# A change to a kernel

A Trainium2 kernel in Tile. Each change is traced through the code before it is run; then its result is given, and at the end why.

## The inputs

From the reference program:

~~~python
D_MODEL = 1024
BATCH = 1
SEQ = 512
DEPTH = 1
CHUNK = 128
SGU_WIDTH = D_MODEL
SGU_GROUPS = 4
SGU_GROUP_DIM = SGU_WIDTH // SGU_GROUPS
RET_HEADS = 4
RET_QK_DIM = 256
RET_V_DIM = 256
RET_WIDTH = RET_HEADS * RET_V_DIM
D_FF = 2816
ROPE_BASE = 10000.0
NORM_EPS = 1e-6
IN_WIDTHS = (SGU_WIDTH, SGU_WIDTH, RET_HEADS * RET_QK_DIM, RET_HEADS * RET_QK_DIM,
             RET_WIDTH, RET_WIDTH, D_MODEL, D_MODEL)
IN_WIDTH = sum(IN_WIDTHS)
kernel_name = "hybrid_sgu_retention_macaron_block"
_drawn_inputs = setup_inputs
def setup_inputs(seed: int = 0) -> dict:
    key = jax.random.key(seed)
    ks = jax.random.split(key, 24)
    L, D = DEPTH, D_MODEL
    def nrm(k, shape, scale):
        return jax.random.normal(k, shape, jnp.float32) * scale
    base_logit = jnp.log(2.0 ** (5.0 + jnp.arange(RET_HEADS, dtype=jnp.float32)) - 1.0)
    return {
        "x": nrm(ks[0], (BATCH, SEQ, D), 1.0),
        "ffn1_norm": 1.0 + nrm(ks[1], (L, D), 0.02),
        "ffn1_w_gate": nrm(ks[2], (L, D, D_FF), D ** -0.5),
        "ffn1_w_up": nrm(ks[3], (L, D, D_FF), D ** -0.5),
        "ffn1_w_down": nrm(ks[4], (L, D_FF, D), D_FF ** -0.5),
        "mix_norm": 1.0 + nrm(ks[5], (L, D), 0.02),
        "w_in": nrm(ks[6], (L, D, IN_WIDTH), D ** -0.5),
        "b_in": nrm(ks[7], (L, IN_WIDTH), 0.02),
        "sgu_norm_g": 1.0 + nrm(ks[8], (L, SGU_WIDTH), 0.02),
        "sgu_norm_b": nrm(ks[9], (L, SGU_WIDTH), 0.02),
        "sgu_w_s": nrm(ks[10], (L, SGU_GROUPS, CHUNK, CHUNK), CHUNK ** -0.5),
        "sgu_b_s": 1.0 + nrm(ks[11], (L, SGU_GROUPS, CHUNK), 0.1),
        "ret_decay_logit": jnp.broadcast_to(base_logit, (L, 2, RET_HEADS)) + nrm(ks[12], (L, 2, RET_HEADS), 0.05),
        "w_branch_a": nrm(ks[13], (L, SGU_WIDTH, D), SGU_WIDTH ** -0.5),
        "w_branch_b": nrm(ks[14], (L, RET_WIDTH, D), RET_WIDTH ** -0.5),
        "w_out": nrm(ks[15], (L, D, D), D ** -0.5),
        "ffn2_norm": 1.0 + nrm(ks[16], (L, D), 0.02),
        "ffn2_w_gate": nrm(ks[17], (L, D, D_FF), D ** -0.5),
        "ffn2_w_up": nrm(ks[18], (L, D, D_FF), D ** -0.5),
        "ffn2_w_down": nrm(ks[19], (L, D_FF, D), D_FF ** -0.5),
        "final_norm": 1.0 + nrm(ks[20], (D,), 0.02),
    }
def setup_inputs(seed=0):
    import zlib
    import numpy as np
    out = dict(_drawn_inputs(seed))
    spreads = {}
    factors = {'ffn1_norm': 5.317,
     'mix_norm': 3.243,
     'b_in': 3.532,
     'sgu_norm_g': 71.14,
     'sgu_norm_b': 65.517,
     'ffn2_norm': 31.209,
     'final_norm': 25.865,
     'sgu_b_s': 12.9,
     'ret_decay_logit': 4.048}
    for name, (base, spread) in spreads.items():
        noise = np.random.default_rng([zlib.crc32(name.encode()), seed]).standard_normal(out[name].shape)
        drawn = base * np.exp(spread * noise) if base else spread * noise
        out[name] = __import__('jax').numpy.asarray(drawn.astype(out[name].dtype))
    for name, factor in factors.items():
        out[name] = (out[name] * factor).astype(out[name].dtype)
    return out
~~~

## The kernel

This version passes the check below. Parts that the changes do not touch are left out, as marked.

~~~python
from contextlib import ExitStack
import numpy as np
import concourse.bass as bass
import concourse.tile as tile
from concourse import mybir
from concourse._compat import with_exitstack
F32 = mybir.dt.float32
F32R = mybir.dt.float32r
BF16 = mybir.dt.bfloat16
AF = mybir.ActivationFunctionType
ALU = mybir.AluOpType
P = 128
WARM = 9
S = 512
D = 1024
KT = D // P
DFF = 2816
NF = DFF // P
HEADS = 4
NT = S // P
CHUNK = 128
GROUPS = 4
EPS = 1e-6
# ... lines 24 to 35 stand in the diff
    sc = ctx.enter_context(tc.tile_pool(name="sc", bufs=6))
    sm = ctx.enter_context(tc.tile_pool(name="sm", bufs=2))
    const = ctx.enter_context(tc.tile_pool(name="const", bufs=1))
    ps = ctx.enter_context(tc.tile_pool(name="ps", bufs=8, space=bass.MemoryType.PSUM))
    dram = ctx.enter_context(tc.tile_pool(name="dram", bufs=1, space=bass.MemoryType.DRAM))
    def A(name, dt=F32R):
        return act.tile([P, S], dt, tag="act", name=name)
    def T(name):
        return sc.tile([P, S], F32, tag="t", name=name)
    def PS(name):
        return ps.tile([P, S], F32, tag="ps", name=name)
    cols = const.tile([P, C_N], F32, name="cols")
    ones = const.tile([P, P], F32, name="ones")
# ... lines 49 to 51 left out
    ident = const.tile([P, P], F32, name="ident")
# ... lines 53 to 55 left out
    neghalf = const.tile([P, NT], F32, name="neghalf")
    nc.vector.memset(neghalf, -0.5)
    def split(src, name, lo_pool=None):
        hi = A(name + "_hi")
        nc.scalar.copy(hi, src)
        lo = A(name + "_lo") if lo_pool is None else lo_pool.tile([P, S], F32R, tag="lo", name=name + "_lo")
        nc.vector.tensor_tensor(out=lo, in0=src, in1=hi.bitcast(F32), op=ALU.subtract)
        return hi, lo
    def load_w(w, k0, nk, c0, nc_, name):
        raw = wp.tile([P, nk, nc_], F32, tag="raw", name=name + "_raw")
        nc.sync.dma_start(
            out=raw, in_=w[k0 * P:(k0 + nk) * P, c0:c0 + nc_].rearrange("(k p) c -> p k c", p=P))
        hi = wp.tile([P, nk, nc_], F32R, tag="whi", name=name + "_whi")
        nc.scalar.copy(hi, raw)
        lo = wp.tile([P, nk, nc_], F32R, tag="wlo", name=name + "_wlo")
        nc.vector.tensor_tensor(out=lo, in0=raw, in1=hi.bitcast(F32), op=ALU.subtract)
        return hi, lo
    def mm3(o, lhi, llo, rhi, rlo, first, last):
        nc.tensor.matmul(o, lhi, rhi, start=first, stop=False)
        nc.tensor.matmul(o, lhi, rlo, start=False, stop=False)
        nc.tensor.matmul(o, llo, rhi, start=False, stop=last)
    def proj(o, wt, j, acts, first=True, last=True):
        whi, wlo = wt
        n = len(acts)
        for k, (hi, lo) in enumerate(acts):
            mm3(o, whi[:, k, j * P:(j + 1) * P], wlo[:, k, j * P:(j + 1) * P], hi, lo,
                first and k == 0, last and k == n - 1)
    class Norm:
        def __init__(self, name):
            self.name, self.acc = name, None
        def add(self, src):
            sq = T(self.name + "_sq")
            self.ins = [nc.scalar.activation(sq, src, AF.Square).ins]
            if self.acc is not None:
                self.ins.append(nc.vector.tensor_tensor(out=sq, in0=sq, in1=self.acc, op=ALU.add).ins)
            self.acc = sq
        def behind(self):
            stack = ExitStack()
            for ins in self.ins:
                stack.enter_context(tc.issue_after(ins))
            return stack
        def stats(self, n):
            pt = PS(self.name + "_pss")
            pv = pt[:, 0:2 * NT].rearrange("p (j two) -> p j two", two=2)
            for j in range(NT):
                nc.tensor.matmul(pv[:, j, :], self.acc[:, j * P:(j + 1) * P], ones[:, 0:2], start=True, stop=True)
            var = sm.tile([P, NT], F32, tag="var", name=self.name + "_var")
            nc.vector.tensor_scalar(out=var, in0=pv[:, :, 0], scalar1=1.0 / n, scalar2=EPS, op0=ALU.mult, op1=ALU.add)
            tok = sm.tile([P, NT], F32, tag="tok", name=self.name + "_tok")
            nc.gpsimd.tensor_tensor(out=tok, in0=var, in1=neghalf, op=ALU.pow)
            tok_hi = sm.tile([P, NT], F32R, tag="tok_hi", name=self.name + "_tok_hi")
            nc.vector.tensor_copy(tok_hi, tok)
            tok_lo = sm.tile([P, NT], F32, tag="tok_lo", name=self.name + "_tok_lo")
            nc.vector.tensor_tensor(out=tok_lo, in0=tok, in1=tok_hi.bitcast(F32), op=ALU.subtract)
            self.diag = []
            for part, t in (("hi", tok_hi.bitcast(F32)), ("lo", tok_lo)):
                dg = A(self.name + "_diag_" + part)
                nc.vector.tensor_tensor(
                    out=dg.rearrange("p (j i) -> p j i", i=P),
                    in0=ident.unsqueeze(1).broadcast_to([P, NT, P]),
                    in1=t.unsqueeze(2).broadcast_to([P, NT, P]), op=ALU.mult)
                self.diag.append(dg)
            return tok
        def spread(self):
            pb = PS(self.name + "_pbc")
            nc.tensor.matmul(pb, ones_r, self.diag[0], start=True, stop=False)
            nc.tensor.matmul(pb, ones_r, self.diag[1], start=False, stop=True)
            return pb
        def spread_sb(self):
            bc = A(self.name + "_bc", F32)
            nc.scalar.copy(bc, self.spread())
            return bc
    def scaled_split(x, col, name):
        g = cols[:, col:col + 1]
        hi = A(name + "_hi")
        nc.scalar.activation(hi, x, AF.Copy, scale=g)
        lo = A(name + "_lo")
# ... lines 133 to 204 stand in the diff
            if p == 6 and aside is not None:
# ... lines 206 to 247 stand in the diff
    sin = hp.tile([P, S], F32, name="sin")
    bvr = hp.tile([P, D], F32, name="bvr")
    E = [hp.tile([P, EW], F32, name=f"E{hd}") for hd in range(HEADS)]
    def tables():
        with tc.issue_after(started[0]), tc.issue_after(started[1]), tc.issue_after(started[2]):
            nc.sync.dma_start(out=cos, in_=cos_d)
            nc.sync.dma_start(out=sin, in_=sin_d)
            nc.sync.dma_start(out=bvr, in_=rows_d[:, R_BVR:R_BVR + D].partition_broadcast(P))
            dec = hp.tile([P, 8], F32, name="dec")
            nc.sync.dma_start(out=dec, in_=rows_d[:, R_DEC:R_DEC + 8].partition_broadcast(P))
            lg = hp.tile([P, 8], F32, name="lg")
# ... lines 259 to 261 left out
            pl = hp.tile([P, 8], F32, name="lg_p")
# ... lines 263 to 269 left out
            for n in range(17, 1, -2):
                nc.vector.scalar_tensor_tensor(out=pl, in0=pl, scalar=1.0 / n, in1=s2, op0=ALU.add, op1=ALU.mult)
            nc.vector.scalar_tensor_tensor(out=pl, in0=pl, scalar=1.0, in1=s1, op0=ALU.add, op1=ALU.mult)
            nc.vector.tensor_scalar(out=lg, in0=dec, scalar1=0.0, scalar2=None, op0=ALU.min)
            nc.vector.scalar_tensor_tensor(out=lg, in0=pl, scalar=-2.0, in1=lg, op0=ALU.mult, op1=ALU.add)
            dd = wp.tile([P, 2, EW], F32, tag="raw", name="dd")
            dlt, dneg = dd[:, 0, :], dd[:, 1, :]
            nc.gpsimd.iota(dlt, pattern=[[1, EW]], base=-3 * P, channel_multiplier=-1, allow_small_or_imprecise_dtypes=True)
            nc.vector.tensor_scalar(out=dneg, in0=dlt, scalar1=-1.0, scalar2=0.0, op0=ALU.mult, op1=ALU.max)
            nc.vector.tensor_scalar(out=dlt, in0=dlt, scalar1=0.0, scalar2=None, op0=ALU.max)
            for hd in range(HEADS):
                t = E[hd]
# ... lines 282 to 291 stand in the diff
            k = k0 + i
            hi, lo = h2[k][0][:, j * P:(j + 1) * P], h2[k][1][:, j * P:(j + 1) * P]
            mm3(o, hi, lo, whi[:, i, :], wlo[:, i, :], first and i == 0, last and i == nk - 1)
    def tok_block(col, name, between=None):
        pv = [PS(name) for _ in range(NT)]
        for half in range(2):
            wt = load_w(w_in, 4 * half, 4, col, 512, f"{name}{half}")
            for j in range(NT):
                tok_proj(pv[j], wt, 0, 4, j, 4 * half, half == 0, half == 1)
            if half == 0 and between is not None:
# ... lines 302 to 337 stand in the diff
                c1, c2, op = (cos, sin, ALU.subtract) if j == 0 else (sin, cos, ALU.add)
                q1 = T(name + "c")
                nc.vector.scalar_tensor_tensor(out=q1, in0=tt[0], scalar=b1, in1=c1, op0=ALU.add, op1=ALU.mult)
                q2 = T(name + "s")
                nc.vector.scalar_tensor_tensor(out=q2, in0=tt[1], scalar=b2, in1=c2, op0=ALU.add, op1=ALU.mult)
                nc.vector.tensor_tensor(out=q1, in0=q1, in1=q2, op=op)
                res.append(split(q1, name))
            return res
        def scores(hd, q, k):
            pt = []
            for m in range(NT):
                po = PS("psc")
                ms = slice(m * P, (m + 1) * P)
# ... lines 351 to 354 left out
                nc.vector.scalar_tensor_tensor(out=t, in0=po, scalar=1.0 / 16, in1=E[hd][:, o:o + S],
                                               op0=ALU.mult, op1=ALU.mult)
                pt.append(split(t, "pt"))
            return pt
        def gate_r(hd, st=None):
            col = OFF_G + 256 * hd
            wt = load_w(w_in, 0, KT, col, 256, f"g{hd}")
            res = []
            for j in range(2):
                pg = PS("pg")
                proj(pg, wt, j, h2)
# ... lines 366 to 373 stand in the diff
            hv = 256 * (hd % 2)
            nrm = Norm("nr")
            pr = []
            for d in range(2):
                po = PS("pr")
                vs = slice(hv + P * d, hv + P * d + P)
                for m in range(NT):
                    mm3(po, v[m][0][:, vs], v[m][1][:, vs], pt[m][0], pt[m][1], m == 0, m == NT - 1)
                nrm.add(po)
                pr.append(po)
            return nrm, pr, g
        def r_out(st):
            nrm, pr, g = st
            rbc = nrm.spread_sb()
            for d in range(2):
                t = T("rt")
# ... lines 390 to 410 stand in the diff
                v = v_pair(hd // 2)
            pt = scores(hd, q, k)
            if hd > 0:
                st[0].stats(256)
            g = gate_r(hd, st)
        del q, k
    with ExitStack() as sctx:
        gp = sctx.enter_context(tc.tile_pool(name="gp", bufs=1))
        ws = gp.tile([P, GROUPS, CHUNK], F32, name="ws")
        nc.sync.dma_start(out=ws, in_=ws_d)
        rows = {}
        for nm, off, n in (("bv", R_BV, D), ("bs", R_BS, 512)):
            t = gp.tile([P, n], F32, name=nm)
            nc.sync.dma_start(out=t, in_=rows_d[:, off:off + n].partition_broadcast(P))
            rows[nm] = t
        vv = [[None, None] for _ in range(NT)]
        stats = gp.tile([P, NT, 2, nc.vector.BN_STATS_DIM], F32, name="stats")
        for half in range(2):
            pv = tok_block(OFF_V + 512 * half, "pva", (lambda: last_st[0].stats(256)) if half == 1 else None)
            if half == 0:
                last_st = pv_mm(HEADS - 1, v, pt, g)
                del v, pt, g
            else:
# ... lines 434 to 442 stand in the diff
        sg = gp.tile([P, D], F32, name="sg")
        nc.sync.dma_start(out=sg, in_=rows_d[:, R_SG:R_SG + D].partition_broadcast(P))
        sb = gp.tile([P, D], F32, name="sb")
        nc.sync.dma_start(out=sb, in_=rows_d[:, R_SB:R_SB + D].partition_broadcast(P))
        mv = gp.tile([P, NT, 2], F32, name="mv")
        for j in range(NT):
            nc.vector.bn_aggr(out=mv[:, j, :], in_=stats[:, j])
        vr = gp.tile([P, NT], F32, name="vr")
        nc.vector.tensor_scalar(out=vr, in0=mv[:, :, 1], scalar1=EPS, scalar2=None, op0=ALU.add)
        nc.gpsimd.tensor_tensor(out=vr, in0=vr, in1=neghalf, op=ALU.pow)
        def v_norm(half):
            hs = slice(512 * half, 512 * half + 512)
            for j in range(NT):
                t = vv[j][half]
                nc.vector.tensor_scalar(out=t, in0=t, scalar1=mv[:, j, 0:1], scalar2=vr[:, j:j + 1],
                                        op0=ALU.subtract, op1=ALU.mult)
                nc.vector.tensor_tensor(out=t, in0=t, in1=sg[:, hs], op=ALU.mult)
                nc.vector.tensor_tensor(out=t, in0=t, in1=sb[:, hs], op=ALU.add)
        us = {}
        def u_pair(p):
            wt = load_w(w_in, 0, KT, OFF_U + 256 * p, 256, f"u{p}")
            for j in range(2):
                i = 2 * p + j
# ... lines 466 to 473 stand in the diff
                i = 2 * p + j
                g_ = i // 2
                po = PS("psg")
                for n in range(NT):
                    nc.tensor.matmul(po[:, n * CHUNK:(n + 1) * CHUNK],
                                     vv[n][i // 4][:, (i % 4) * P:(i % 4 + 1) * P], ws[:, g_, :],
                                     start=True, stop=True)
                t = T("st")
                nc.vector.tensor_tensor(
                    out=t.rearrange("p (n c) -> p n c", c=CHUNK),
                    in0=po.rearrange("p (n c) -> p n c", c=CHUNK),
# ... lines 485 to 495 left out
        u_pair(3)
        s_pair(2)
        s_pair(3)
    mix = []
    for mp in range(4):
        tga = load_w(w_in, 0, KT, OFF_GA + 256 * mp, 256, f"ga{mp}")
        tgb = load_w(w_in, 0, KT, OFF_GB + 256 * mp, 256, f"gb{mp}")
        gates = []
        for off, wt in ((OFF_GA, tga), (OFF_GB, tgb)):
            for j in range(2):
# ... lines 506 to 513 stand in the diff
        for j in range(2):
            pa = PS("pa")
            proj(pa, ta, j, a)
            nc.vector.tensor_tensor(out=gates[j], in0=pa, in1=gates[j], op=ALU.mult)
        tb = load_w(wb, 0, KT, 256 * mp, 256, f"wb{mp}")
        for j in range(2):
            pb = PS("pb")
            proj(pb, tb, j, r)
            nc.vector.tensor_tensor(out=gates[2 + j], in0=pb, in1=gates[2 + j], op=ALU.mult)
# ... lines 523 to 624 stand in the diff
    ang = (np.arange(S, dtype=np.float32)[:, None] * theta[None, :]).astype(np.float32)
    return np.ascontiguousarray(np.cos(ang).T), np.ascontiguousarray(np.sin(ang).T)
def kernel(x, ffn1_norm, ffn1_w_gate, ffn1_w_up, ffn1_w_down, mix_norm, w_in, b_in,
           sgu_norm_g, sgu_norm_b, sgu_w_s, sgu_b_s, ret_decay_logit,
           w_branch_a, w_branch_b, w_out, ffn2_norm, ffn2_w_gate, ffn2_w_up, ffn2_w_down,
           final_norm):
    import concourse.bacc as bacc
    from concourse.bass_utils import run_bass_kernel_spmd as run
    c = np.ascontiguousarray
    def col(v):
# ... lines 635 to 656 stand in the diff
~~~

## The check

Each version is built for the chip and then run in the instruction-level simulator with its race detector on. The run must end, and the outputs must be finite and agree with the reference within bounds. A version can fail by a data race, a semaphore race, a deadlock, NaN or inf, wrong values, a read of memory that it has not written, or a refusal by the build. The simulator fills memory that was never written with NaN and refuses most reads of bytes that still belong to an earlier tile. Tile gives a tile its slot at its first write; tiles of one tag take their slots in the order in which the code first writes them, while other ready work may be reordered; a deadlock over slots is found when the kernel is built.

## Change 1, to the kernel above

~~~diff
--- before.py
+++ after.py
@@ -24,12 +24,12 @@
 ENGINES = {mybir.EngineType.PE, mybir.EngineType.SP, mybir.EngineType.Activation, mybir.EngineType.DVE, mybir.EngineType.Pool}
 EW = S + 3 * P
 OFF_U, OFF_V, OFF_Q, OFF_K, OFF_VR, OFF_G, OFF_GA, OFF_GB = (i * 1024 for i in range(8))
-C_G1, C_GM, C_G2, C_GF, C_B = 0, 8, 16, 24, 32
-C_N = 96
-R_BV, R_BVR, R_SG, R_SB, R_BS, R_DEC = 0, 1024, 2048, 3072, 4096, 4608
-R_N = 4616
+C_G1, C_GM, C_G2, C_B = 0, 8, 16, 24
+C_N = 88
+R_BV, R_BVR, R_SG, R_SB, R_BS, R_DEC, R_GF = 0, 1024, 2048, 3072, 4096, 4608, 4616
+R_N = 5640
 @with_exitstack
-def block_kernel(ctx, tc, xT, wg1, wu1, wd1, w_in, wa, wb, wo, wg2, wu2, wd2, cols_d, rows_d, ws_d, cos_d, sin_d, out):
+def block_kernel(ctx, tc, xT, xr, wg1, wu1, wd1, w_in, wa, wb, wo, wg2, wu2, wd2, cols_d, rows_d, ws_d, cos_d, sin_d, out):
     nc = tc.nc
     act = ctx.enter_context(tc.tile_pool(name="act", bufs=60))
     wp = ctx.enter_context(tc.tile_pool(name="wp", bufs=2))
@@ -133,72 +133,129 @@
         nc.vector.scalar_tensor_tensor(out=lo, in0=x, scalar=g, in1=hi.bitcast(F32), op0=ALU.mult, op1=ALU.subtract)
         return hi, lo
     started = []
-    def ffn(tag, x, h, norm, wg, wu, wd, on_x, first=None, last=None, last_weights=None, aside=None):
+    GT = NT // 2
+    GS = S // 2
+    class TokNorm:
+        def __init__(self, name, x):
+            self.name, self.x, self.xn = name, x, {}
+            self.ss = sm.tile([P, NT, 2], F32, tag="ss", name=name + "_ss")
+            self.tok = sm.tile([P, NT], F32, tag="tok", name=name + "_tok")
+        def add(self, j, half):
+            junk = T(self.name + "_sq")
+            nc.scalar.activation(junk, self.x[j][half], AF.Square, accum_out=self.ss[:, j, half:half + 1])
+        def stats(self, j0, n):
+            js = slice(j0, j0 + n)
+            var = sm.tile([P, NT], F32, tag="var", name=self.name + "_var")[:, 0:n]
+            nc.vector.tensor_tensor(out=var, in0=self.ss[:, js, 0], in1=self.ss[:, js, 1], op=ALU.add)
+            nc.vector.tensor_scalar(out=var, in0=var, scalar1=1.0 / D, scalar2=EPS, op0=ALU.mult, op1=ALU.add)
+            nc.gpsimd.tensor_tensor(out=self.tok[:, js], in0=var, in1=neghalf[:, 0:n], op=ALU.pow)
+        def scale(self, j0, n):
+            for half in range(2):
+                for j in range(j0, j0 + n):
+                    t = T(self.name + "_xn")
+                    nc.scalar.activation(t, self.x[j][half], AF.Copy, scale=self.tok[:, j:j + 1])
+                    self.xn[j, half] = t
+        def turn(self, g, col, h):
+            gs = slice(g * GS, (g + 1) * GS)
+            for mp in range(KT // 2):
+                pt = PS(self.name + "_pt")
+                for i in range(2):
+                    m = 2 * mp + i
+                    for jj in range(GT):
+                        nc.tensor.transpose(pt[:, (i * GT + jj) * P:(i * GT + jj + 1) * P],
+                                            self.xn[g * GT + jj, m // 4][:, (m % 4) * P:(m % 4 + 1) * P], ident)
+                for i in range(2):
+                    m = 2 * mp + i
+                    if g == 0:
+                        h.append((A(self.name + "_h_hi"), A(self.name + "_h_lo")))
+                    hi, lo = h[m]
+                    src = pt[:, i * GS:(i + 1) * GS]
+                    gm = cols[:, col + m:col + m + 1]
+                    nc.scalar.activation(hi[:, gs], src, AF.Copy, scale=gm)
+                    nc.vector.scalar_tensor_tensor(out=lo[:, gs], in0=src, scalar=gm, in1=hi[:, gs].bitcast(F32),
+                                                   op0=ALU.mult, op1=ALU.subtract)
+    def proj_group(o, wt, j, acts, g):
+        gs = slice(g * GS, (g + 1) * GS)
+        whi, wlo = wt
+        n = len(acts)
+        for k, (hi, lo) in enumerate(acts):
+            mm3(o[:, gs], whi[:, k, j * P:(j + 1) * P], wlo[:, k, j * P:(j + 1) * P], hi[:, gs], lo[:, gs],
+                k == 0, k == n - 1)
+    CHUNKS = [(0, 8), (8, 8), (16, 6)]
+    def ffn(tag, x, h, norm, wg, wu, wd, first, end, aside=None):
         bc = None
         hidden = {}
-        chunks = [(0, 8), (8, 8), (16, 6)]
         def weights(p):
             wgt = load_w(wg, 0, KT, p * 256, 256, f"{tag}g{p}")
-            with norm.behind() if p == 0 else ExitStack():
-                return wgt, load_w(wu, 0, KT, p * 256, 256, f"{tag}u{p}")
+            return wgt, load_w(wu, 0, KT, p * 256, 256, f"{tag}u{p}")
         def gate_up(p, wt):
             nonlocal bc
             pss = []
             for j in range(2):
                 pg = PS(f"{tag}pg")
                 proj(pg, wt[0], j, h)
-                if bc is None and j == 0:
+                if norm is not None and bc is None and j == 0:
                     norm.stats(D)
                 pu = PS(f"{tag}pu")
                 proj(pu, wt[1], j, h)
                 pss.append((pg, pu))
-                if bc is None:
+                if norm is not None and bc is None:
                     bc = norm.spread_sb()
             return pss
         def evacuate(p, pss):
             for j, (pg, pu) in enumerate(pss):
                 tgt = T(f"{tag}tg")
-                nc.vector.tensor_tensor(out=tgt, in0=pg, in1=bc, op=ALU.mult)
-                nc.scalar.activation(tgt, tgt, AF.Silu)
                 tut = T(f"{tag}tu")
-                nc.vector.tensor_tensor(out=tut, in0=pu, in1=bc, op=ALU.mult)
-                nc.vector.tensor_tensor(out=tut, in0=tut, in1=tgt, op=ALU.mult)
+                if norm is None:
+                    nc.scalar.activation(tgt, pg, AF.Silu)
+                    nc.vector.tensor_tensor(out=tut, in0=pu, in1=tgt, op=ALU.mult)
+                else:
+                    nc.vector.tensor_tensor(out=tgt, in0=pg, in1=bc, op=ALU.mult)
+                    nc.scalar.activation(tgt, tgt, AF.Silu)
+                    nc.vector.tensor_tensor(out=tut, in0=pu, in1=bc, op=ALU.mult)
+                    nc.vector.tensor_tensor(out=tut, in0=tut, in1=tgt, op=ALU.mult)
                 hidden[2 * p + j] = split(tut, f"{tag}hid")
         def down(c):
-            f0, nf = chunks[c]
+            f0, nf = CHUNKS[c]
             acts = [hidden.pop(f0 + i) for i in range(nf)]
-            for mp in range(4):
-                wt = load_w(wd, f0, nf, mp * 256, 256, f"{tag}d{c}_{mp}")
-                pd = [PS(f"{tag}pd") for _ in range(2)]
-                for j in range(2):
-                    proj(pd[j], wt, j, acts[:-2], last=False)
-                for j in range(2):
-                    whi, wlo = wt
-                    for i, (hi, lo) in enumerate(acts[-2:]):
-                        k = nf - 2 + i
-                        mm3(pd[j], whi[:, k, j * P:(j + 1) * P], wlo[:, k, j * P:(j + 1) * P], hi, lo, False, i == 1)
-                for j in range(2):
-                    m = 2 * mp + j
-                    nc.vector.scalar_tensor_tensor(out=x[m], in0=pd[j], scalar=0.5, in1=x[m], op0=ALU.mult, op1=ALU.add)
-                    if c == len(chunks) - 1:
-                        on_x(m)
-        p0 = 0
-        if first is not None:
-            with tc.manual_schedule(engines=ENGINES):
-                pss0 = first([(PS(f"{tag}pg"), PS(f"{tag}pu")) for _ in range(2)])
-                wt = weights(1)
-                for k in range(KT):
-                    norm.add(x[k])
-                pss = gate_up(1, wt)
-                for eng in (mybir.EngineType.SP, mybir.EngineType.Activation, mybir.EngineType.DVE):
-                    started.append([i for i in nc.cur_bb.bb.instructions if i.engine == eng][-1])
-            evacuate(0, pss0)
-            evacuate(1, pss)
-            p0 = 2
+            hf = nf // 2
+            for half in range(2):
+                pd = [PS(f"{tag}pd") for _ in range(NT)]
+                for kh in range(2):
+                    whi, wlo = load_w(wd, f0 + hf * kh, hf, 512 * half, 512, f"{tag}d{c}_{half}{kh}")
+                    for j in range(NT):
+                        js = slice(j * P, (j + 1) * P)
+                        for i in range(hf):
+                            hi, lo = acts[hf * kh + i]
+                            mm3(pd[j], hi[:, js], lo[:, js], whi[:, i, :], wlo[:, i, :],
+                                kh == 0 and i == 0, kh == 1 and i == hf - 1)
+                for j in range(NT):
+                    nc.vector.scalar_tensor_tensor(out=x[j][half], in0=pd[j], scalar=0.5, in1=x[j][half],
+                                                   op0=ALU.mult, op1=ALU.add)
+        def last_weights():
+            f0, nf = CHUNKS[2]
+            w = {}
+            for half in range(2):
+                for k0 in range(0, nf, 3):
+                    raw = wp.tile([P, 3, 512], F32, tag="raw", name="last_raw")
+                    nc.sync.dma_start(
+                        out=raw, in_=wd[(f0 + k0) * P:(f0 + k0 + 3) * P, 512 * half:512 * half + 512].rearrange(
+                            "(k p) c -> p k c", p=P))
+                    for i in range(3):
+                        w[half, k0 + i] = split(raw[:, i, :], "last")
+            return w
+        def last_part(w, acts, j, half):
+            js = slice(j * P, (j + 1) * P)
+            po = PS(f"{tag}pl")
+            nf = len(acts)
+            for k in range(nf):
+                mm3(po, acts[k][0][:, js], acts[k][1][:, js], *w[half, k], k == 0, k == nf - 1)
+            nc.vector.scalar_tensor_tensor(out=x[j][half], in0=po, scalar=0.5, in1=x[j][half], op0=ALU.mult, op1=ALU.add)
+        p0 = first(weights, gate_up, evacuate)
         for p in range(p0, NF // 2):
             wt = weights(p)
-            if last is not None and p == NF // 2 - 1:
-                last_w = last_weights(wd, *chunks[2])
+            if p == NF // 2 - 1:
+                last_w = last_weights()
             evacuate(p, gate_up(p, wt))
             if p == 4:
                 down(0)
@@ -206,42 +263,54 @@
                 aside()
             if p == 8:
                 down(1)
-        if last is None:
-            down(2)
-        else:
-            f0, nf = chunks[2]
-            last(last_w, [hidden.pop(f0 + i) for i in range(nf)])
-    x = [A(f"x{k}", F32) for k in range(KT)]
+        del h[:]
+        acts = [hidden.pop(CHUNKS[2][0] + i) for i in range(CHUNKS[2][1])]
+        end(lambda j, half: last_part(last_w, acts, j, half))
+    xf = [A(f"xf{k}", F32) for k in range(KT)]
+    x = None
     h = []
     norm = Norm("n1")
-    def first(pss):
-        warm = T("warm")
-        nc.vector.memset(warm[:, 0:S // 2], 0.0)
-        nc.scalar.activation(neghalf, neghalf, AF.Silu)
-        nc.vector.memset(neghalf, -0.5)
-        pw = PS("warm")
-        for _ in range(WARM):
-            nc.tensor.matmul(pw, warm[:, 0:P // 2].bitcast(BF16), warm[:, 0:S // 2].bitcast(BF16), start=True, stop=True)
-        for k in range(KT):
-            nc.sync.dma_start(out=x[k], in_=xT[k * P:(k + 1) * P, :])
-            if k == 0:
-                nc.sync.dma_start(out=cols, in_=cols_d)
-            raw = A("first_raw", F32)
-            for i, w in enumerate((wg1, wu1)):
-                nc.sync.dma_start(out=raw[:, 256 * i:256 * (i + 1)], in_=w[k * P:(k + 1) * P, 0:256])
-            h.append(scaled_split(x[k], C_G1 + k, "h1"))
-            whi, wlo = split(raw, "first")
-            for j in range(2):
-                for i in range(2):
-                    js = slice(256 * i + j * P, 256 * i + (j + 1) * P)
-                    mm3(pss[j][i], whi[:, js], wlo[:, js], *h[k], k == 0, k == KT - 1)
-        return pss
-    h2, norm2 = [], Norm("n2")
-    x_dram = dram.tile([D, S], F32, name="x_dram")
-    def on_x1(m):
-        h2.append(scaled_split(x[m], C_GM + m, "h2"))
-        norm2.add(x[m])
-        nc.sync.dma_start(out=x_dram[m * P:(m + 1) * P, :], in_=x[m])
+    def load_x(src):
+        t = [[A(f"x{j}{half}", F32) for half in range(2)] for j in range(NT)]
+        for j in range(NT):
+            for half in range(2):
+                nc.sync.dma_start(out=t[j][half], in_=src[j * P:(j + 1) * P, 512 * half:512 * half + 512])
+        return t
+    def first1(weights, gate_up, evacuate):
+        with tc.manual_schedule(engines=ENGINES):
+            pss = [(PS("apg"), PS("apu")) for _ in range(2)]
+            warm = T("warm")
+            nc.vector.memset(warm[:, 0:S // 2], 0.0)
+            nc.scalar.activation(neghalf, neghalf, AF.Silu)
+            nc.vector.memset(neghalf, -0.5)
+            pw = PS("warm")
+            for _ in range(WARM):
+                nc.tensor.matmul(pw, warm[:, 0:P // 2].bitcast(BF16), warm[:, 0:S // 2].bitcast(BF16), start=True, stop=True)
+            for k in range(KT):
+                nc.sync.dma_start(out=xf[k], in_=xT[k * P:(k + 1) * P, :])
+                if k == 0:
+                    nc.sync.dma_start(out=cols, in_=cols_d)
+                raw = A("first_raw", F32)
+                for i, w in enumerate((wg1, wu1)):
+                    nc.sync.dma_start(out=raw[:, 256 * i:256 * (i + 1)], in_=w[k * P:(k + 1) * P, 0:256])
+                h.append(scaled_split(xf[k], C_G1 + k, "h1"))
+                whi, wlo = split(raw, "first")
+                for j in range(2):
+                    for i in range(2):
+                        js = slice(256 * i + j * P, 256 * i + (j + 1) * P)
+                        mm3(pss[j][i], whi[:, js], wlo[:, js], *h[k], k == 0, k == KT - 1)
+            wt = weights(1)
+            for k in range(KT):
+                norm.add(xf[k])
+            ps1 = gate_up(1, wt)
+            for eng in (mybir.EngineType.SP, mybir.EngineType.Activation, mybir.EngineType.DVE):
+                started.append([i for i in nc.cur_bb.bb.instructions if i.engine == eng][-1])
+        del xf[:]
+        evacuate(0, pss)
+        evacuate(1, ps1)
+        return 2
+    h2 = []
+    x_dram = dram.tile([S, D], F32, name="x_dram")
     hctx = ExitStack()
     hp = hctx.enter_context(tc.tile_pool(name="hp", bufs=1))
     cos = hp.tile([P, S], F32, name="cos")
@@ -282,10 +351,52 @@
                 nc.vector.tensor_scalar(out=t, in0=dlt, scalar1=lg[:, hd:hd + 1], scalar2=None, op0=ALU.mult)
                 nc.vector.scalar_tensor_tensor(out=t, in0=dneg, scalar=lg[:, 4 + hd:5 + hd], in1=t, op0=ALU.mult, op1=ALU.add)
                 nc.scalar.activation(t, t, AF.Exp)
-    ffn("a", x, h, norm, wg1, wu1, wd1, on_x1, first, aside=tables)
-    del h, x
+    xd = [None]
+    class X:
+        def __getitem__(self, j):
+            if xd[0] is None:
+                with tc.issue_after(started[0]):
+                    xd[0] = load_x(xr)
+            return xd[0][j]
+    early = {}
     def bias(col):
         return cols[:, C_B + col // P:C_B + col // P + 1]
+    def hand_over(tag, x, col, h, parts, part, keep):
+        n = TokNorm(tag, x)
+        def block(g, half):
+            for j in range(g * GT, (g + 1) * GT):
+                part(j, half)
+                n.add(j, half)
+                if keep is not None:
+                    nc.sync.dma_start(out=keep[j * P:(j + 1) * P, 512 * half:512 * half + 512], in_=x[j][half])
+        with tc.manual_schedule(engines=ENGINES):
+            block(0, 0)
+            block(0, 1)
+            n.stats(0, GT)
+            n.scale(0, GT)
+            todo = parts()
+            block(1, 0)
+            n.turn(0, col, h)
+            block(1, 1)
+            n.stats(GT, GT)
+            n.scale(GT, GT)
+            for wt, po, j in todo:
+                proj_group(po, wt, j, h, 0)
+            n.turn(1, col, h)
+            for wt, po, j in todo:
+                proj_group(po, wt, j, h, 1)
+    def end1(part):
+        def parts():
+            early["q"] = [PS("q") for _ in range(2)]
+            early["k"] = [PS("k") for _ in range(2)]
+            res = []
+            for nm, off in (("q", OFF_Q), ("k", OFF_K)):
+                wt = load_w(w_in, 0, KT, off, 256, nm + "0")
+                res += [(wt, early[nm][j], j) for j in range(2)]
+            return res
+        hand_over("n2", xd[0], C_GM, h2, parts, part, x_dram)
+    ffn("a", X(), h, norm, wg1, wu1, wd1, first1, end1, aside=tables)
+    xd[0] = None
     def tok_proj(o, wt, j0, nk, j, k0, first, last):
         whi, wlo = wt
         for i in range(nk):
@@ -302,36 +413,24 @@
                 between()
         return pv
     a, r = [], []
-    q0 = load_w(w_in, 0, KT, OFF_Q, 256, "q0")
     with hctx:
-        bc = tok = None
         def v_pair(hp_):
             pv = tok_block(OFF_VR + 512 * hp_, "pv")
             out_ = []
             for j in range(NT):
                 t = T("vt")
-                nc.vector.scalar_tensor_tensor(out=t, in0=pv[j], scalar=tok[:, j:j + 1],
-                                               in1=bvr[:, 512 * hp_:512 * hp_ + 512], op0=ALU.mult, op1=ALU.add)
+                nc.vector.tensor_tensor(out=t, in0=pv[j], in1=bvr[:, 512 * hp_:512 * hp_ + 512], op=ALU.add)
                 out_.append(split(t, "v"))
             return out_
-        def rot(off, hd, name, between=None, wt=None):
-            nonlocal bc
+        def rot(off, hd, name):
             col = off + 256 * hd
-            if wt is None:
+            if hd == 0:
+                tt = early.pop(name)
+            else:
                 wt = load_w(w_in, 0, KT, col, 256, f"{name}{hd}")
-            tt = []
-            for j in range(2):
-                pq = PS(name)
-                proj(pq, wt, j, h2)
-                tt.append(pq)
-                if j == 0 and between is not None:
-                    between()
-            if bc is None:
-                bc = norm2.spread_sb()
-            for j in range(2):
-                t = T(name + "t")
-                nc.vector.tensor_tensor(out=t, in0=tt[j], in1=bc, op=ALU.mult)
-                tt[j] = t
+                tt = [PS(name) for _ in range(2)]
+                for j in range(2):
+                    proj(tt[j], wt, j, h2)
             b1, b2 = bias(col), bias(col + P)
             res = []
             for j in range(2):
@@ -366,8 +465,7 @@
                 if j == 0 and st is not None:
                     r_out(st)
                 t = A("g", F32)
-                nc.vector.tensor_tensor(out=t, in0=pg, in1=bc, op=ALU.mult)
-                nc.scalar.activation(t, t, AF.Silu, bias=bias(col + P * j))
+                nc.scalar.activation(t, pg, AF.Silu, bias=bias(col + P * j))
                 res.append(t)
             return res
         def pv_mm(hd, v, pt, g):
@@ -390,21 +488,10 @@
                 nc.vector.tensor_tensor(out=t, in0=pr[d], in1=rbc, op=ALU.mult)
                 nc.vector.tensor_tensor(out=t, in0=t, in1=g[d], op=ALU.mult)
                 r.append(split(t, "r"))
-        def stats2():
-            nonlocal tok
-            tok = norm2.stats(D)
         st = v = None
         for hd in range(HEADS):
-            if hd == 0:
-                q = rot(OFF_Q, hd, "q", stats2, q0)
-            else:
-                q = rot(OFF_Q, hd, "q")
-            if hd == 0:
-                with norm2.behind():
-                    k0 = load_w(w_in, 0, KT, OFF_K, 256, "k0")
-                k = rot(OFF_K, hd, "k", wt=k0)
-            else:
-                k = rot(OFF_K, hd, "k")
+            q = rot(OFF_Q, hd, "q")
+            k = rot(OFF_K, hd, "k")
             if hd > 0:
                 st = pv_mm(hd - 1, v, pt, g)
             if hd % 2 == 0:
@@ -434,9 +521,7 @@
                 r_out(last_st)
             for j in range(NT):
                 t = A("va", F32)
-                nc.vector.scalar_tensor_tensor(out=t, in0=pv[j], scalar=tok[:, j:j + 1],
-                                               in1=rows["bv"][:, 512 * half:512 * half + 512],
-                                               op0=ALU.mult, op1=ALU.add)
+                nc.vector.tensor_tensor(out=t, in0=pv[j], in1=rows["bv"][:, 512 * half:512 * half + 512], op=ALU.add)
                 nc.scalar.activation(t, t, AF.Gelu)
                 nc.vector.bn_stats(out=stats[:, j, half, :], in_=t)
                 vv[j][half] = t
@@ -466,8 +551,7 @@
                 pu = PS("pu")
                 proj(pu, wt, j, h2)
                 t = A("ut", F32)
-                nc.vector.tensor_tensor(out=t, in0=pu, in1=bc, op=ALU.mult)
-                nc.scalar.activation(t, t, AF.Gelu, bias=bias(OFF_U + P * i))
+                nc.scalar.activation(t, pu, AF.Gelu, bias=bias(OFF_U + P * i))
                 us[i] = t
         def s_pair(p):
             for j in range(2):
@@ -506,8 +590,7 @@
                 pg = PS("pgt")
                 proj(pg, wt, j, h2)
                 t = T("gt")
-                nc.vector.tensor_tensor(out=t, in0=pg, in1=bc, op=ALU.mult)
-                nc.scalar.activation(t, t, AF.Sigmoid, bias=bias(off + P * (2 * mp + j)))
+                nc.scalar.activation(t, pg, AF.Sigmoid, bias=bias(off + P * (2 * mp + j)))
                 gates.append(t)
         ta = load_w(wa, 0, KT, 256 * mp, 256, f"wa{mp}")
         pas = []
@@ -523,102 +606,44 @@
             nc.vector.tensor_tensor(out=gates[j], in0=gates[j], in1=gates[2 + j], op=ALU.add)
             mix.append(split(gates[j], "mix"))
     del a, r, h2
-    x = []
-    for k in range(KT):
-        t = A(f"xb{k}", F32)
-        nc.sync.dma_start(out=t, in_=x_dram[k * P:(k + 1) * P, :])
-        x.append(t)
-    h3, norm3 = [], Norm("n3")
-    for mp in range(4):
-        wt = load_w(wo, 0, KT, 256 * mp, 256, f"wo{mp}")
-        for j in range(2):
-            m = 2 * mp + j
-            po = PS("po")
-            proj(po, wt, j, mix)
-            nc.vector.tensor_tensor(out=x[m], in0=po, in1=x[m], op=ALU.add)
-            h3.append(scaled_split(x[m], C_G2 + m, "h3"))
-            norm3.add(x[m])
-    del mix
-    lp = ctx.enter_context(tc.tile_pool(name="lp", bufs=6))
-    def last_weights(wd, f0, nf):
-        w = {}
-        for cp in range(2):
-            for k0 in range(0, nf, 3):
-                raw = wp.tile([P, 3, 512], F32, tag="raw", name="last_raw")
-                nc.sync.dma_start(out=raw, in_=wd[(f0 + k0) * P:(f0 + k0 + 3) * P, 512 * cp:512 * cp + 512].rearrange(
-                    "(k p) c -> p k c", p=P))
-                for i in range(3):
-                    w[cp, k0 + i] = split(raw[:, i, :], "last", lp if cp else None)
-        return w
-    def last(w, acts):
-        nf = len(acts)
-        HS = S // 2
-        nt = NT // 2
-        class Half:
-            def __init__(self, half):
-                self.hs = slice(half * HS, (half + 1) * HS)
-                self.acc = T("n4_acc")[:, 0:HS]
-                self.sqs = [self.acc]
-                self.xg = wp.tile([P, KT, HS], F32, tag="raw", name="n4_xg")
-            def down(self, ms, split_k=True):
-                pd = {m: PS("bpd")[:, 0:HS] for m in ms}
-                for ks in (range(nf - 2), range(nf - 2, nf)) if split_k else (range(nf),):
-                    for m in ms:
-                        cs = slice((m % 4) * P, (m % 4 + 1) * P)
-                        for k in ks:
-                            whi, wlo = w[m // 4, k]
-                            mm3(pd[m], whi[:, cs], wlo[:, cs], acts[k][0][:, self.hs], acts[k][1][:, self.hs],
-                                k == 0, k == nf - 1)
-                for m in ms:
-                    xm = x[m][:, self.hs]
-                    nc.vector.scalar_tensor_tensor(out=xm, in0=pd[m], scalar=0.5, in1=xm, op0=ALU.mult, op1=ALU.add)
-                    if m == 0:
-                        nc.scalar.activation(self.acc, xm, AF.Square)
-                    else:
-                        sq = T("n4_sq")[:, 0:HS]
-                        nc.scalar.activation(sq, xm, AF.Square)
-                        if m < KT - 2:
-                            nc.vector.tensor_tensor(out=self.acc, in0=self.acc, in1=sq, op=ALU.add)
-                        else:
-                            self.sqs.append(sq)
-                    nc.scalar.activation(self.xg[:, m, :], xm, AF.Copy, scale=cols[:, C_GF + m:C_GF + m + 1])
-            def stats(self):
-                pt = PS("n4_pss")
-                pv = pt[:, 0:2 * nt].rearrange("p (j two) -> p j two", two=2)
-                for j in range(nt):
-                    js = slice(j * P, (j + 1) * P)
-                    for i, sq in enumerate(self.sqs):
-                        nc.tensor.matmul(pv[:, j, :], sq[:, js], ones[:, 0:2], start=i == 0, stop=i == 2)
-                var = sm.tile([P, NT], F32, tag="var", name="n4_var")[:, 0:nt]
-                nc.vector.tensor_scalar(out=var, in0=pv[:, :, 0], scalar1=1.0 / D, scalar2=EPS,
-                                        op0=ALU.mult, op1=ALU.add)
-                tok = sm.tile([P, NT], F32, tag="tok", name="n4_tok")[:, 0:nt]
-                nc.gpsimd.tensor_tensor(out=tok, in0=var, in1=neghalf[:, 0:nt], op=ALU.pow)
-                self.diag = T("n4_diag")[:, 0:HS]
-                nc.vector.tensor_tensor(
-                    out=self.diag.rearrange("p (j i) -> p j i", i=P), in0=ident.unsqueeze(1).broadcast_to([P, nt, P]),
-                    in1=tok.unsqueeze(2).broadcast_to([P, nt, P]), op=ALU.mult)
-            def store(self):
-                pb = PS("n4_pbc")[:, 0:HS]
-                nc.tensor.matmul(pb, ones, self.diag, start=True, stop=True)
-                for m in range(0, KT, 2):
-                    y = self.xg[:, m:m + 2, :]
-                    nc.vector.tensor_tensor(out=y, in0=y, in1=pb.unsqueeze(1).broadcast_to([P, 2, HS]), op=ALU.mult)
-                    nc.sync.dma_start(out=out[m * P:(m + 2) * P, self.hs].rearrange("(k p) c -> p k c", p=P), in_=y)
-        with tc.manual_schedule(engines=ENGINES):
-            h0, h1 = Half(0), Half(1)
-            h0.down(range(0, 4))
-            for m in range(4, KT, 2):
-                h0.down(range(m, m + 2))
-            h1.down(range(0, 2))
-            h0.stats()
-            h1.down(range(2, 4))
-            h0.store()
-            h1.down(range(4, 6))
-            h1.down(range(6, 8), False)
-            h1.stats()
-            h1.store()
-    ffn("b", x, h3, norm3, wg2, wu2, wd2, None, last=last, last_weights=last_weights)
+    x = load_x(x_dram)
+    wos = {(half, kh): load_w(wo, 4 * kh, 4, 512 * half, 512, f"wo{half}{kh}") for half in range(2) for kh in range(2)}
+    h3 = []
+    def wo_part(j, half):
+        js = slice(j * P, (j + 1) * P)
+        po = PS("po")
+        for k in range(KT):
+            whi, wlo = wos[half, k // 4]
+            mm3(po, mix[k][0][:, js], mix[k][1][:, js], whi[:, k % 4, :], wlo[:, k % 4, :], k == 0, k == KT - 1)
+        nc.vector.tensor_tensor(out=x[j][half], in0=po, in1=x[j][half], op=ALU.add)
+    pss0 = [(PS("bpg"), PS("bpu")) for _ in range(2)]
+    def parts2():
+        res = []
+        for i, w in enumerate((wg2, wu2)):
+            wt = load_w(w, 0, KT, 0, 256, f"b{i}0")
+            res += [(wt, pss0[j][i], j) for j in range(2)]
+        return res
+    hand_over("n3", x, C_G2, h3, parts2, wo_part, None)
+    del mix[:]
+    def first2(weights, gate_up, evacuate):
+        evacuate(0, pss0)
+        return 1
+    def end2(part):
+        n = TokNorm("n4", x)
+        gf = wp.tile([P, D], F32, tag="raw", name="gf")
+        nc.sync.dma_start(out=gf, in_=rows_d[:, R_GF:R_GF + D].partition_broadcast(P))
+        for j in range(NT):
+            for half in range(2):
+                part(j, half)
+                n.add(j, half)
+            n.stats(j, 1)
+            for half in range(2):
+                hs = slice(512 * half, 512 * half + 512)
+                y = T("y")
+                nc.vector.scalar_tensor_tensor(out=y, in0=x[j][half], scalar=n.tok[:, j:j + 1], in1=gf[:, hs],
+                                               op0=ALU.mult, op1=ALU.mult)
+                nc.sync.dma_start(out=out[j * P:(j + 1) * P, hs], in_=y)
+    ffn("b", x, h3, None, wg2, wu2, wd2, first2, end2)
 def _tables():
     d = 256
     theta = (np.float32(10000.0) ** (-np.arange(0, d, 2, dtype=np.float32) / np.float32(d))).astype(np.float32)
@@ -635,22 +660,23 @@
         return np.asarray(v).reshape(-1, P).T
     cos, sin = _tables()
     arrays = {
-        "xT": c(np.asarray(x)[0].T),
+        "xT": c(np.asarray(x)[0].T), "xr": c(np.asarray(x)[0]),
         "wg1": c(ffn1_w_gate[0]), "wu1": c(ffn1_w_up[0]), "wd1": c(ffn1_w_down[0]),
         "w_in": c(w_in[0]), "wa": c(w_branch_a[0]), "wb": c(w_branch_b[0]), "wo": c(w_out[0]),
         "wg2": c(ffn2_w_gate[0]), "wu2": c(ffn2_w_up[0]), "wd2": c(ffn2_w_down[0]),
-        "cols": c(np.concatenate([col(ffn1_norm), col(mix_norm), col(ffn2_norm), col(final_norm), col(b_in)], axis=1)),
+        "cols": c(np.concatenate([col(ffn1_norm), col(mix_norm), col(ffn2_norm), col(b_in)], axis=1)),
         "rows": c(np.concatenate([np.asarray(b_in)[0, OFF_V:OFF_V + D], np.asarray(b_in)[0, OFF_VR:OFF_VR + D],
                                   np.asarray(sgu_norm_g)[0], np.asarray(sgu_norm_b)[0],
-                                  np.asarray(sgu_b_s)[0].reshape(-1), np.asarray(ret_decay_logit)[0].reshape(-1)]))[None],
+                                  np.asarray(sgu_b_s)[0].reshape(-1), np.asarray(ret_decay_logit)[0].reshape(-1),
+                                  np.asarray(final_norm).reshape(-1)]))[None],
         "ws": c(np.asarray(sgu_w_s)[0].transpose(2, 0, 1)),
         "cos": cos, "sin": sin,
     }
     nc = bacc.Bacc("TRN2", target_bir_lowering=False, num_devices=1)
     args = [nc.dram_tensor(f"in_{n}", a.shape, F32, kind="ExternalInput").ap() for n, a in arrays.items()]
-    out = nc.dram_tensor("out_y", (D, S), F32, kind="ExternalOutput").ap()
+    out = nc.dram_tensor("out_y", (S, D), F32, kind="ExternalOutput").ap()
     with tile.TileContext(nc) as tc:
         block_kernel(tc, *args, out)
     res = run(nc, [{f"in_{n}": np.asarray(a) for n, a in arrays.items()}], core_ids=[0])
     y = res.results[0]["out_y"]
-    return c(y.T)[None]
+    return c(y)[None]
~~~

### Trace

1. The diff, hunk by hunk.
 - Constants: `C_GF` goes, `C_B` becomes 24, `C_N` 88, `R_GF` 4616, `R_N` 5640; new input `xr`.
 - `TokNorm`, `proj_group`: tags "ss", "var", "tok" in `sm`, "t" in `sc`, "ps" banks, "act" tiles.
 - `ffn`: token-major `down`, `last_weights` (24 "act" tiles, "raw"), `last_part`, `first`/`end` callbacks.
 - `first1`, `load_x`, `xf`, `x_dram` as [S, D].
 - `X`, `hand_over`, `end1`, `early`: a manual schedule over all engines.
 - `rot`, `v_pair`, gates, `u_pair`: the multiplications by `bc`/`tok` go.
 - Tail: `wos` (four `load_w` results), `wo_part`, `parts2`, `first2`, `end2`; pool `lp` goes.
 - Host: `xr`, the moved final norm, output [S, D].

2. Column and row indices. Three norms give 3×8 = 24 columns and `b_in` gives 8192/128 = 64, so 88, which is `C_N`. Rows: 4608 + 8 = 4616, plus 1024 = 5640, which is `R_N`. The `rows` concatenation appends `final_norm` last. `C_B` is used by `bias` only through its name. These close.

3. When does a tile give its slot back: at its last access, or when its Python name dies? In the passing code `Half(0)` and `Half(1)` each keep `acc` and two `sqs` alive, six "t" tiles, and `diag` adds one each, while `norm.acc` of n1, n2 and n3 is also still named. That exceeds `bufs=6`, yet that version passes, so names alone do not hold slots; a release follows the tile's last access. The counts below use that rule.

4. "act" slots in ffn "a". At p = 10: x 8, h 16, `bc` 1, `last_w` 2×6×2 = 24, hidden 16..19 give 8: 57. Hidden 20 and 21 would add 4, making 61 against `bufs=60`. Is that a block? `h` is last read by `gate_up(10)`, whose matmuls come before `evacuate(10)` in the code, so 16 slots come back without needing hidden 21. Closed.

5. `hand_over("n2", ...)` and its "act" tiles. At the start x 8, `last_w` 24, acts 12 make 44; `n.turn(0, col, h)` adds 16, making 60. The half-0 weights were last read in `block(1, 0)`, which stands before `turn(0)`, so 12 of those are already free. Fits.

6. "t" slots there. `n.scale(0, GT)` leaves 4 `xn` tiles; `block(1, 0)` writes `junk` tiles that nobody reads, one per j, using the other two slots. `turn(0)` then reads the four, and `scale(GT, GT)` reuses them. Fits.

7. PSUM groups in one bank. `proj_group` for g = 0 finishes columns 0:256 with k = 7 before g = 1 issues `k == 0` with start on columns 256:512. The second start clears written bits over the bank. The Trainium skill's PSUM page says that only bits are cleared and the data stays, and group 0 adds nothing further, so the sums survive. Banks: four held (`early`, or `pss0`), four left for `pl`/`po` and `pt`. Closed.

8. The transposes: `xn` is F32 [128 tokens, 128 features], `ident` is F32, the output an F32 PSUM slice of 128 columns; four slices of 128 fill a bank of 512. Readers are ScalarE and VectorE, with one PSUM tensor each (`src`; `hi` is SBUF). `tok` is made by GpSimd from SBUF operands `var` and `neghalf`. Legal.

9. Weight slots in the first hand-over. `end1.parts` calls `load_w` twice (q, k), so tags "whi" and "wlo" each hold two tiles until the `proj_group` calls end. `wp` is opened with `bufs=2`. No other `load_w` stands between the two calls and the last read. `last_part` reads "act" tiles. Fits exactly.

10. Weight slots in the second hand-over. The line is
 `wos = {(half, kh): load_w(wo, 4 * kh, 4, 512 * half, 512, ...) for half in range(2) for kh in range(2)}`.
 The calls come in the order (0,0), (0,1), (1,0), (1,1). Each writes one `tag="whi"` tile and one `tag="wlo"` tile. That is four tiles per tag against two slots. Is an earlier one finished before the third is needed?
 - Slots 0 and 1 of "whi" go to (0,0) and (0,1). The `nc.scalar.copy(hi, raw)` of (1,0) needs the slot of one of those.
 - The readers of (0,0) and (0,1): `wo_part(j, 0)` with `wos[half, k // 4]`. `wo_part(0,0)` and `wo_part(1,0)` run in `block(0, 0)`; `wo_part(2,0)` and `wo_part(3,0)` run in `block(1, 0)`. So both slots are held until `block(1, 0)` ends.
 - Between them stands `block(0, 1)`: `wo_part(0,1)` issues its first matmul with `wos[1, 0]`, which has no slot.

11. Could the schedule run `block(1, 0)` first? The blocks stand inside `with tc.manual_schedule(engines=ENGINES)`, which names PE among its engines, so PE is meant to keep the code's order. Apart from that, `po = PS("po")` is one tag "ps": the `po` of `wo_part(0,1)` must be first written before that of `wo_part(2,0)`, and its first write is the matmul reading `wos[1, 0]`. Both ways the order is fixed.

12. The cycle then reads: the copy into `wos[1,0]` waits for a "whi" slot; the slot waits for `wo_part(3,0)` in `block(1, 0)`; that follows `wo_part(0,1)` in `block(0, 1)`; that reads `wos[1,0]`. The same ring exists for "wlo". `parts()`, lying between them, wants two more tiles of each tag and makes nothing freer. No data or timing breaks this ring.

13. Could the build refuse earlier for space or a bad name? `lp` (12 KiB) is gone and the `sm` growth is 32 bytes per slot; `gf` is 4 KiB in an 8 KiB "raw" slot. `xd`, `early`, `started` are defined before use; `X.__getitem__` serves `x[j][half]` in `down(0)` first. Nothing found there.

14. The remaining places. `end2` reads `gf` after its DMA and `n.tok[:, j:j+1]` after `stats(j, 1)`; its "act" sum is 8 + 16 + 24 + 12 = 60, within 60. `x_dram` is [S, D], written and read with the same slices.

15. Weighing: every other suspicion closes. The four `wos` tiles over two slots, with half 0 needed again after half 1, form a cycle on every schedule, and one over slots is found when the kernel is built. The forecast is a deadlock, met before any simulation.

Verdict before the run: it deadlocks (chance of passing: 3 in 100).

### Result

The version deadlocked.

~~~text
DeadlockException: Deadlock detected!
Tile wo10_whi_5916 (needed by I-5917, InstTensorCopy from kernel.py::69) is waiting for a slot of tag 'whi' of pool 'wp' (bufs=2); all of that tag's slots are held by wo00_whi_5904, wo01_whi_5910.
Tile b00_raw_6058 (needed by I-6059, InstDMACopy from kernel.py::66) is waiting for a slot of tag 'raw' of pool 'wp' (bufs=2); all of that tag's slots are held by wo10_raw_5914, wo11_raw_5920.
If the tiles on a line above must be live at the same time, raise bufs= for their tag or give some of them another tag.
  line 678, in kernel: with tile.TileContext(nc) as tc:
~~~

## Trying a fix

Step 10 found this ring. In the message, wo10_whi_5916 is its third "whi" tile; wo00_whi_5904 and wo01_whi_5910 hold both slots until `block(1, 0)`. The second line's b00_raw_6058 follows from it: wo10_raw_5914 and wo11_raw_5920 cannot be split.

~~~diff
--- before.py
+++ after.py
@@ -608,5 +608,13 @@
     del a, r, h2
     x = load_x(x_dram)
-    wos = {(half, kh): load_w(wo, 4 * kh, 4, 512 * half, 512, f"wo{half}{kh}") for half in range(2) for kh in range(2)}
+    wos = {}
+    for half in range(2):
+        for kh in range(2):
+            raw = wp.tile([P, 4, 512], F32, tag="raw", name=f"wo{half}{kh}_raw")
+            nc.sync.dma_start(
+                out=raw, in_=wo[4 * kh * P:(4 * kh + 4) * P, 512 * half:512 * half + 512].rearrange(
+                    "(k p) c -> p k c", p=P))
+            for i in range(4):
+                wos[half, 4 * kh + i] = split(raw[:, i, :], "wo")
     h3 = []
     def wo_part(j, half):
@@ -614,6 +622,5 @@
         po = PS("po")
         for k in range(KT):
-            whi, wlo = wos[half, k // 4]
-            mm3(po, mix[k][0][:, js], mix[k][1][:, js], whi[:, k % 4, :], wlo[:, k % 4, :], k == 0, k == KT - 1)
+            mm3(po, mix[k][0][:, js], mix[k][1][:, js], *wos[half, k], k == 0, k == KT - 1)
         nc.vector.tensor_tensor(out=x[j][half], in0=po, in1=x[j][half], op=ALU.add)
     pss0 = [(PS("bpg"), PS("bpu")) for _ in range(2)]
~~~

The weights now lie in 32 "act" tiles, so "whi" and "wlo" serve only `parts2`, and each "raw" slot frees after its splits. With x 8 and mix 16 the "act" count is 56 of 60. `turn(0)` wants 16 more, and half 0 has by then given back 16 through `block(1, 0)`. No SBUF is added. The risk is a fault in ffn "b" or `end2`, or in simulated values, hidden until now; a pass is likelier. Chance of passing: 82 in 100.

The patched version passed the check.

The run confirms that the deadlock is gone and that nothing behind it fails the check; the patched version was not run on a chip. The patch cures the fault for the check, keeps the change's block order and adds no order of its own. It gives up "act" slots, 56 of 60 in use by count. The forecast's "serve only `parts2`" holds for this hand-over and no further: `weights` in ffn "b" also fills those tags through `load_w`. No other printed place needs mending.

## Why change 1 failed

The rule is the message's: two slots cannot hold four tiles that must be live together. That the four must be live together comes from the code's order, half 0, half 1, half 0.

Before the change, each `wo` tile was loaded inside the `mp` loop and read in full by the two `proj` calls of that pass. No later pass came back to it, so two slots were enough.

On a chip. The build stops while the instructions are being ordered, so no program exists and nothing reaches a chip.

The trace in hindsight. The forecast was right, and by the true cause: step 10 counts four `wos` tiles against two slots and step 12 closes the ring.

Step 14 is false in one number: for `end2`, "its "act" sum is 8 + 16 + 24 + 12 = 60". By the rule of step 3, the 16 `h` tiles are last read in `gate_up(10)`, so `end2` starts with 8 + 24 + 12 = 44.

Step 11 rests partly on a reading of `manual_schedule`, that it keeps PE in code order; the result fits it, and the order of the "ps" tiles gives the same ring. Step 12 leaves out that "raw" is blocked too, which the message adds.

To carry over. When weight tiles are loaded ahead into a tag, count them against `bufs` and list the last reader of each in the issued order: a tile that was written before a later tile of the same tag, and is still to be read after that later tile's reader, keeps its slot across that reader. When such tiles fill all of `bufs`, the later tile never gets a slot.
